# A change to a kernel

A Trainium2 kernel in Tile. Each change is traced through the code before it is run; then its result is given, and at the end why.

## The inputs

From the reference program:

~~~python
D_MODEL = 2048
BATCH = 1
SEQ = 256
DEPTH = 1
GRID_W = 64
HEAD_DIM = 128
NA_HEADS = 8
NA_WIDTH = NA_HEADS * HEAD_DIM
NA_WIN_ROWS = 8
NA_WIN_COLS = 16
DIFF_HEADS = 4
DIFF_QK_DIM = HEAD_DIM
DIFF_V_DIM = 2 * HEAD_DIM
DIFF_QK_WIDTH = DIFF_HEADS * 2 * DIFF_QK_DIM
DIFF_WIDTH = DIFF_HEADS * DIFF_V_DIM
MIX_WIDTH = NA_WIDTH + DIFF_WIDTH
IN_WIDTH = 3 * NA_WIDTH + 2 * DIFF_QK_WIDTH + DIFF_WIDTH
D_FF = -(-8 * D_MODEL // (3 * 256)) * 256
REL_BUCKETS = 32
REL_MAX_DIST = 128
Q_BLOCK = 128
LN_EPS = 1e-5
DEEPNORM_ALPHA = (2.0 * DEPTH) ** 0.25
DEEPNORM_BETA = (8.0 * DEPTH) ** -0.25
kernel_name = "hybrid_natten_diffattn_deepnorm_encoder"
_drawn_inputs = setup_inputs
def setup_inputs(seed: int = 0) -> dict:
    key = jax.random.key(seed)
    ks = jax.random.split(key, 20)
    f32 = jnp.float32
    beta = DEEPNORM_BETA
    col_scale = np.ones((IN_WIDTH,), dtype=np.float32)
    col_scale[2 * NA_WIDTH:3 * NA_WIDTH] = beta
    col_scale[IN_WIDTH - DIFF_WIDTH:] = beta
    w_in = jax.random.normal(ks[1], (DEPTH, D_MODEL, IN_WIDTH), f32) * (D_MODEL ** -0.5) * jnp.asarray(col_scale)
    return {
        'x': jax.random.normal(ks[0], (BATCH, SEQ, D_MODEL), f32),
        'ln_in_g': 1.0 + 0.02 * jax.random.normal(ks[2], (D_MODEL,), f32),
        'ln_in_b': 0.02 * jax.random.normal(ks[3], (D_MODEL,), f32),
        'w_in': w_in,
        'na_rpb': 0.1 * jax.random.normal(ks[4], (DEPTH, NA_HEADS, 2 * NA_WIN_ROWS - 1, 2 * NA_WIN_COLS - 1), f32),
        'lambda_q1': 0.1 * jax.random.normal(ks[5], (DEPTH, DIFF_QK_DIM), f32),
        'lambda_k1': 0.1 * jax.random.normal(ks[6], (DEPTH, DIFF_QK_DIM), f32),
        'lambda_q2': 0.1 * jax.random.normal(ks[7], (DEPTH, DIFF_QK_DIM), f32),
        'lambda_k2': 0.1 * jax.random.normal(ks[8], (DEPTH, DIFF_QK_DIM), f32),
        'diff_subln_g': 1.0 + 0.02 * jax.random.normal(ks[9], (DEPTH, DIFF_V_DIM), f32),
        'rel_bias_table': 0.1 * jax.random.normal(ks[10], (REL_BUCKETS, DIFF_HEADS), f32),
        'w_out': jax.random.normal(ks[11], (DEPTH, MIX_WIDTH, D_MODEL), f32) * (MIX_WIDTH ** -0.5) * beta,
        'ln1_g': 1.0 + 0.02 * jax.random.normal(ks[12], (DEPTH, D_MODEL), f32),
        'ln1_b': 0.02 * jax.random.normal(ks[13], (DEPTH, D_MODEL), f32),
        'w_gate': jax.random.normal(ks[14], (DEPTH, D_MODEL, D_FF), f32) * (D_MODEL ** -0.5) * beta,
        'w_up': jax.random.normal(ks[15], (DEPTH, D_MODEL, D_FF), f32) * (D_MODEL ** -0.5) * beta,
        'w_down': jax.random.normal(ks[16], (DEPTH, D_FF, D_MODEL), f32) * (D_FF ** -0.5) * beta,
        'ln2_g': 1.0 + 0.02 * jax.random.normal(ks[17], (DEPTH, D_MODEL), f32),
        'ln2_b': 0.02 * jax.random.normal(ks[18], (DEPTH, D_MODEL), f32),
    }
def setup_inputs(seed=0):
    import zlib
    import numpy as np
    out = dict(_drawn_inputs(seed))
    spreads = {}
    factors = {'na_rpb': 32.744,
     'lambda_k2': 7.165,
     'diff_subln_g': 22.679,
     'ln1_g': 7.96,
     'ln1_b': 7.7,
     'ln2_g': 7.858,
     'ln2_b': 8.027}
    for name, (base, spread) in spreads.items():
        noise = np.random.default_rng([zlib.crc32(name.encode()), seed]).standard_normal(out[name].shape)
        drawn = base * np.exp(spread * noise) if base else spread * noise
        out[name] = __import__('jax').numpy.asarray(drawn.astype(out[name].dtype))
    for name, factor in factors.items():
        out[name] = (out[name] * factor).astype(out[name].dtype)
    return out
~~~

## The kernel

This version passes the check below. Lines that stand in the diff are not repeated here, as marked.

~~~python
from contextlib import ExitStack
import numpy as np
import concourse.bass as bass
import concourse.tile as tile
from concourse import mybir
from concourse._compat import with_exitstack
F32 = mybir.dt.float32
F32R = mybir.dt.float32r
AF = mybir.ActivationFunctionType
ALU = mybir.AluOpType
AX = mybir.AxisListType
P = 128
S = 256
D = 2048
KT = D // P
DFF = 5632
NFC = DFF // 512
KF = DFF // P
NA_H = 8
DF_H = 4
GW = 64
ALPHA = 2.0 ** 0.25
EPS = 1e-5
# ... lines 24 to 60 stand in the diff
    tmp = ctx.enter_context(tc.tile_pool(name="tmp", bufs=2))
    slab = ctx.enter_context(tc.tile_pool(name="slab", bufs=46))
    dram = ctx.enter_context(tc.tile_pool(name="dram", bufs=1, space=bass.MemoryType.DRAM))
    ps_acc = ctx.enter_context(tc.tile_pool(name="ps_acc", bufs=6, space=bass.MemoryType.PSUM))
    ps_side = ctx.enter_context(tc.tile_pool(name="ps_side", bufs=2, space=bass.MemoryType.PSUM))
    uid = [0]
    def nm(s):
        uid[0] += 1
# ... lines 69 to 76 stand in the diff
    def load_x(t):
        for c in range(4):
            nc.sync.dma_start(chunk(h[t], c), A["x"][0, t * P : (t + 1) * P, c * 512 : (c + 1) * 512])
    def bcast_vec(ap):
        ts = [slot([P, 1024]) for _ in range(2)]
        for i in range(2):
            nc.gpsimd.dma_start(ts[i], ap[:, i * 1024 : (i + 1) * 1024].to_broadcast([P, 1024]))
        return ts
    units = []
    def add_group(name, ks, srcs, lhs):
        for i, k in enumerate(ks):
            units.append(dict(group=name, k=k, first=i == 0, last=i == len(ks) - 1, srcs=srcs, lhs=lhs))
    W_IN = A["w_in"][0]
    W_OUT = A["w_out"][0]
    W_G = A["w_gate"][0]
    W_U = A["w_up"][0]
    W_D = A["w_down"][0]
    hT, mixT, h1T, mid = {}, {}, {}, {}
    for name, off in (("dq", 3072), ("dk", 4096), ("dv", 5120), ("nq", 0), ("nk", 1024), ("nv", 2048)):
        add_group(name, range(KT), [W_IN[:, off : off + 1024]], hT)
    for n in range(2):
        add_group(("o", n), list(range(8, 16)) + list(range(8)), [W_OUT[:, n * 1024 : (n + 1) * 1024]], mixT)
    for c in range(NFC):
        add_group(("f", c), range(KT), [W_G[:, c * 512 : (c + 1) * 512], W_U[:, c * 512 : (c + 1) * 512]], h1T)
    for n in range(2):
        add_group(("d", n), range(KF), [W_D[:, n * 1024 : (n + 1) * 1024]], mid)
    U = len(units)
    raw, wh, wl = {}, {}, {}
    def load(u):
        if u >= U:
            return
        r = slot([P, 1024])
        raw[u] = r
        k, srcs = units[u]["k"], units[u]["srcs"]
        w = 1024 // len(srcs)
        for i, src in enumerate(srcs):
            nc.sync.dma_start(r[:, i * w : (i + 1) * w], src[k * P : (k + 1) * P, :])
    def split_hi(u):
        wh[u] = slot([P, 1024], F32R)
# ... lines 116 to 123 stand in the diff
            split_lo(u)
    acc = {}
# ... lines 126 to 132 stand in the diff
        xl = xl[:, t * P : (t + 1) * P]
        st, sp = un["first"], un["last"]
        hi, lo = wh[u], wl[u]
        nc.tensor.matmul(a0, xh, hi[:, :512], start=st, stop=False)
        nc.tensor.matmul(a1, xh, hi[:, 512:], start=st, stop=False)
        nc.tensor.matmul(a0, xh, lo[:, :512], start=False, stop=False)
        nc.tensor.matmul(a1, xh, lo[:, 512:], start=False, stop=False)
        nc.tensor.matmul(a0, xl, hi[:, :512], start=False, stop=sp)
        nc.tensor.matmul(a1, xl, hi[:, 512:], start=False, stop=sp)
# ... lines 142 to 159 stand in the diff
            stats[key] = small.tile([P, 4, 6], F32, tag="stats", name=nm("stats"))
        nc.vector.bn_stats(stats[key][:, c, :], src)
    def rsqrt(dst, src, mul, post=None):
        nc.gpsimd.tensor_scalar(dst, src, mul, EPS, op0=ALU.mult, op1=ALU.add)
        w = dst.shape[1]
        nc.gpsimd.tensor_tensor(dst, dst, mhalf if w == 1 else mhalf.to_broadcast([P, w]), op=ALU.pow)
        if post is not None:
            nc.gpsimd.tensor_scalar(dst, dst, post, 0.0, op0=ALU.mult, op1=ALU.add)
    def ln_end(key):
        mv[key] = small.tile([P, 2], F32, tag="mv", name=nm("mv"))
        nc.vector.bn_aggr(mv[key], stats[key])
        rstd[key] = small.tile([P, 1], F32, tag="rstd", name=nm("rstd"))
        rsqrt(rstd[key], mv[key][:, 1:2], 1.0)
    def ln_scale(key, y, g):
        nc.vector.scalar_tensor_tensor(y, y, mv[key][:, 0:1], g, op0=ALU.subtract, op1=ALU.mult)
    def ln_shift(key, y, b):
        nc.vector.scalar_tensor_tensor(y, y, rstd[key], b, op0=ALU.mult, op1=ALU.add)
    def new_T(store, tiles, j):
        hi = slot([P, 4, S], F32R)
        lo = slot([P, 4, S], F32R)
        tiles[j] = (hi, lo)
        for i in range(4):
            store[4 * j + i] = (hi[:, i, :], lo[:, i, :])
    def pe_transpose4(nat):
        bk = bank()
# ... lines 185 to 191 stand in the diff
        bv = bk.rearrange("p (a b) -> p a b", b=P)
        hs, ls = hi[:, :, t * P : (t + 1) * P], lo[:, :, t * P : (t + 1) * P]
# ... lines 194 to 222 stand in the diff
    ident = const.tile([P, P], F32, name="ident")
    nc.scalar.dma_start(ident, A["c_ident"])
    load_x(0)
    load(0)
    load(1)
    load_x(1)
    for u in range(2, NPRE):
        load(u)
    mhalf = const.tile([P, 1], F32, name="mhalf")
    nc.gpsimd.memset(mhalf, -0.5)
# ... lines 233 to 240 stand in the diff
    g_in = [slot([P, 1024]) for _ in range(2)]
# ... lines 242 to 248 stand in the diff
    def spread_end(i):
        nc.scalar.copy(chunk(g_in if i < 4 else b_in, i % 4), rows.pop(i))
    ln_chunk(("in", 0), 0, chunk(h[0], 0))
    nc.vector.tensor_tensor(gbl, gbrow, gbh.bitcast(F32), op=ALU.subtract)
    for c in range(1, 4):
        ln_chunk(("in", 0), c, chunk(h[0], c))
    ln_end(("in", 0))
    for c in range(3):
        spread(c)
        spread(4 + c)
    for i in (0, 4, 1, 5, 2, 6):
# ... lines 260 to 287 stand in the diff
    nlam = const.tile([P, 1], F32, name="nlam")
    t5 = []
    def setup():
        onehot = slot([32, 512])
        nc.gpsimd.dma_start(onehot, A["c_onehot"])
        nc.gpsimd.dma_start(rel, A["rel_bias_table"])
        lv = slot([P, 4, P])
        for i, n in enumerate(("lambda_q1", "lambda_k1", "lambda_q2", "lambda_k2")):
            nc.gpsimd.dma_start(lv[:, i, :], A[n].to_broadcast([P, P]))
# ... lines 297 to 310 stand in the diff
                t5[qt],
                bass.AP(tensor=diag_d.tensor, offset=diag_d.offset + qt * P, ap=[[1, P], [512, DF_H], [1, S]]),
            )
        lp = small.tile([P, 2, P], F32, tag="lp", name="lp", bufs=1)
# ... lines 315 to 340 stand in the diff
            nc.vector.tensor_tensor_reduce(
                out=s[:, i, :],
                in0=bk[:, i * S : (i + 1) * S],
                in1=bias[i],
                scale=1.0,
                scalar=-3.0e38,
                op0=ALU.add,
                op1=ALU.max,
# ... lines 349 to 358 stand in the diff
        for kt in range(2):
            for qt in range(2):
                nc.tensor.transpose(
                    out=bk[:, kt * S + qt * P : kt * S + (qt + 1) * P],
# ... lines 363 to 370 stand in the diff
            yield None
        free[what] -= n
    def diff_head(hd):
        while have.get("dq", 0) < 4 or have.get("dk", 0) < 4 or "setup" not in have:
            yield None
# ... lines 376 to 416 stand in the diff
        rs = small.tile([P, 2], F32, tag="rs", name=nm("rs"))
# ... lines 418 to 424 stand in the diff
                nc.tensor.transpose(
                    out=bk[:, half * S + qt * P : half * S + (qt + 1) * P],
                    in_=o[:, qt, half * P : (half + 1) * P],
                    identity=ident,
                )
        j = 2 + hd // 2
        if j not in mixT_tiles:
            new_T(mixT, mixT_tiles, j)
        hi, lo = mixT_tiles[j]
        for half in range(2):
            i = 2 * (hd % 2) + half
            src = bk[:, half * S : (half + 1) * S]
            nc.scalar.activation(hi[:, i, :], src, AF.Copy, scale=subg[:, half : half + 1])
            nc.vector.scalar_tensor_tensor(
                lo[:, i, :], src, subg[:, half : half + 1], hi[:, i, :].bitcast(F32), op0=ALU.mult, op1=ALU.subtract
# ... lines 440 to 451 stand in the diff
                    offset=rpb.offset + hd * 15 * 31 + (7 - qr) * 31 - 48,
                    ap=[[1, GW], [31, 4], [1, GW]],
                ),
            )
# ... lines 456 to 465 stand in the diff
                nb[:, qt, :].rearrange("p (a b) -> p a b", b=GW)[:, :, ::-1],
                cap.rearrange("p (a b) -> p a b", b=GW),
# ... lines 468 to 500 stand in the diff
            new_T(mixT, mixT_tiles, j)
        hi, lo = mixT_tiles[j]
# ... lines 503 to 519 stand in the diff
        if name in ("dq", "dk", "nq", "nk"):
            nat = slot([P, 1024])
# ... lines 522 to 539 stand in the diff
            for i in range(2):
                y = chunk(h[t], 2 * n + i)
                nc.vector.scalar_tensor_tensor(y, y, ALPHA, a[i], op0=ALU.mult, op1=ALU.add)
                ln_chunk(("1", t), 2 * n + i, y)
            if n == 0 and t == 1:
                ln1["g"] = bcast_vec(A["ln1_g"])
# ... lines 546 to 562 stand in the diff
                ln2["g"] = bcast_vec(A["ln2_g"])
                ln2["b"] = bcast_vec(A["ln2_b"])
# ... lines 565 to 571 stand in the diff
        ln_chunk(("2", t), c, y)
# ... lines 573 to 610 stand in the diff
            f = u < NF0 or FFN <= u < FFN + NF1
            yield 0, u, f
# ... lines 613 to 623 stand in the diff
                yield 1, t1, False
                t1 += 1
    def last_steps():
        us = range(U - L2, U)
        for u in us:
            split(u)
            need(1, u)
        for i, a in enumerate(acc[1]):
            sl = slice(i * 512, i * 512 + 512)
            for u in us:
                xh, xl = (x[:, P:] for x in mid[units[u]["k"]])
                nc.tensor.matmul(a, xh, wh[u][:, sl], start=False, stop=False)
# ... lines 636 to 657 stand in the diff
def _constants():
    limits = [8, 12, 16, 23, 32, 46, 64, 91]
    onehot = np.zeros((32, 512), np.float32)
    for i in range(511):
        r = i - 255
        n = abs(r)
        b = n if n < 8 else 7 + sum(n >= x for x in limits)
        onehot[b + (16 if r > 0 else 0), 510 - i] = 1.0
    q = np.arange(128)[:, None] % GW
    k = np.arange(256)[None, :] % GW
    start = np.clip(q - 8, 0, GW - 16)
    cap = np.where((k >= start) & (k < start + 16), np.float32(3e38), np.float32(MASKED)).astype(np.float32)
    return {"c_onehot": onehot, "c_cap": cap, "c_ident": np.eye(128, dtype=np.float32)}
def kernel(**inputs):
    import concourse.bacc as _bacc
    import concourse.tile as _tile
    from concourse import mybir as _mybir
    from concourse.bass_utils import run_bass_kernel_spmd as _run
    nc = _bacc.Bacc("TRN2", target_bir_lowering=False, num_devices=1)
    arrays, args = {}, {}
    given = {name: np.ascontiguousarray(inputs[name]) for name in _INS}
    given["na_rpb"] = np.ascontiguousarray(inputs["na_rpb"][..., ::-1])
    given.update(_constants())
    for name, a in given.items():
        if a.ndim == 1:
            a = a.reshape(1, -1)
        arrays[f"in_{name}_dram"] = a
        args[name] = nc.dram_tensor(f"in_{name}_dram", a.shape, _mybir.dt.from_np(a.dtype), kind="ExternalInput").ap()
    out = nc.dram_tensor("out_0_dram", (1, S, D), F32, kind="ExternalOutput").ap()
    with _tile.TileContext(nc) as tc:
        layer_kernel(tc, args, out)
    r = _run(nc, [arrays], core_ids=[0])
    return r.results[0]["out_0_dram"]
~~~

## The check

Each version is built for the chip and then run in the instruction-level simulator with its race detector on. The run must end, and the outputs must be finite and agree with the reference within bounds. A version can fail by a data race, a semaphore race, a deadlock, NaN or inf, wrong values, a read of memory that it has not written, or a refusal by the build. The simulator fills memory that was never written with NaN and refuses most reads of bytes that still belong to an earlier tile. Tile gives a tile its slot at its first write; tiles of one tag take their slots in the order in which the code first writes them, while other ready work may be reordered; a deadlock over slots is found when the kernel is built.

## Change 1, to the kernel above

~~~diff
--- before.py
+++ after.py
@@ -24,37 +24,141 @@
 LAM_INIT = 0.8 - 0.6 * 1.0
 QSCALE = 128.0 ** -0.5
 MASKED = -1e30
+ALL = slice(None)
+SLACK = 1.6
+BACKLOG = 3.0
+SPARE = 1.5
+URGENT = 3
+class Engine:
+    def __init__(self, timed, engine, name):
+        self.timed, self.engine, self.name = timed, engine, name
+    def __getattr__(self, op):
+        def call(*args, **kw):
+            result = getattr(self.engine, op)(*args, **kw)
+            outs, ins = [], []
+            for i, (key, x) in enumerate([("", x) for x in args] + list(kw.items())):
+                if hasattr(x, "tensor") and hasattr(x, "ap"):
+                    (outs if key in ("out", "accum_out") or (i == 0 and not key) else ins).append(x)
+            self.timed.note(self.name, op, outs, ins)
+            return result
+        return call
+class Timed:
+    LATENCY = dict(pe=0.2, act=0.15, dve=0.13, pool=0.1, dma=1.2)
+    def __init__(self, nc):
+        self.nc = nc
+        self.clock = dict(pe=0.0, act=0.0, dve=0.0, pool=0.0, dma=0.7)
+        self.cells = {}
+        self.tensor = Engine(self, nc.tensor, "pe")
+        self.scalar = Engine(self, nc.scalar, "act")
+        self.vector = Engine(self, nc.vector, "dve")
+        self.gpsimd = Engine(self, nc.gpsimd, "pool")
+        self.sync = Engine(self, nc.sync, "sp")
+    def __getattr__(self, name):
+        return getattr(self.nc, name)
+    def times(self, ap):
+        name, dims = ap.tensor.name, list(ap.ap)
+        if name not in self.cells:
+            self.cells[name] = (np.zeros(64), np.zeros(64))
+        at = np.array([ap.offset % dims[0][0] if dims[0][0] > 0 else 0])
+        for step, num in dims[1:]:
+            at = np.add.outer(at, np.arange(num) * step).ravel()
+        return (*self.cells[name], np.unique(at // 64 % 64))
+    def ready(self, *aps):
+        return max([float(w[c].max()) for w, _, c in map(self.times, aps)], default=0.0)
+    def idle(self, *aps):
+        return max([float(max(w.max(), r.max())) for w, r, _ in map(self.times, aps)], default=0.0)
+    def note(self, name, op, outs, ins):
+        n = max(int(np.prod([c for _, c in list(x.ap)[1:]])) for x in outs + ins)
+        start = self.ready(*ins)
+        for w, r, c in map(self.times, outs):
+            start = max(start, float(r[c].max()), float(w[c].max()) if name != "pe" and op != "dma_start" else 0.0)
+        if op == "dma_start":
+            dims = [c for _, c in list(outs[0].ap)]
+            rows = np.prod(dims[:-1])
+            if name in self.clock:
+                start = self.clock[name] = max(self.clock[name], start) + (1.05 if name == "pool" else 0.1)
+            end = max(self.clock["dma"], start) + float(max(rows * dims[-1] * 4 / 360e3, rows * 0.0026))
+            if name == "pool":
+                end += 2.0
+            name = "dma"
+        else:
+            first = str(ins[0].dtype) if ins else ""
+            wide = any(bass.MemoryType.PSUM in str(getattr(x.tensor, "_space", "")) for x in ins)
+            m = int(np.prod([c for _, c in list(outs[0].ap)[1:]]))
+            if name == "pe":
+                cost = 0.107 if op == "transpose" else m / 2400 * (4 if first.endswith("float32") else 1) + 0.003
+            elif name == "act":
+                cost = 0.1 + n / 1200
+            elif name == "dve":
+                fast = op in ("tensor_scalar", "tensor_copy") and not wide
+                cost = 0.07 + n / (1920 if fast else 960)
+            else:
+                cost = 0.1 + n / 400
+            end = max(self.clock[name], start) + cost
+        self.clock[name] = end
+        for w, r, c in map(self.times, ins):
+            r[c] = np.maximum(r[c], end)
+        for w, r, c in map(self.times, outs):
+            w[c] = end + self.LATENCY[name]
+    def follows(self, tile, last):
+        self.times(tile)[1][:] = self.idle(last)
 class Side:
-    def __init__(self):
-        self.now = 0
+    def __init__(self, nc, banks):
+        self.nc, self.banks = nc, banks
         self.tasks = []
-    def add(self, gen, wait=1, first=False):
-        self.tasks.insert(0 if first else len(self.tasks), [self.now + abs(wait), wait > 0, gen])
-    def run(self):
-        self.now += 1
-        left = {True: 1, False: 2}
+    def add(self, gen, first=False):
+        task = [None, gen]
+        self.tasks.insert(0 if first else len(self.tasks), task)
+    def advance(self, task):
+        try:
+            task[0] = next(task[1])
+        except StopIteration:
+            self.tasks.remove(task)
+    def look(self):
         for task in list(self.tasks):
-            when, kind, gen = task
-            if when > self.now or not left[kind]:
-                continue
-            try:
-                wait = next(gen)
-            except StopIteration:
-                self.tasks.remove(task)
-                left[kind] -= 1
-                continue
-            if wait is not None:
-                left[kind] -= 1
-                task[0], task[1] = self.now + abs(wait), wait > 0
+            if task[0] is None:
+                self.advance(task)
+    def at(self, task):
+        engine, aps = task[0]
+        when = self.nc.ready(*aps)
+        return max(when, self.nc.idle(*self.banks[-2:-1])) if engine == "pe" else when
+    def elementwise(self, now, backlog):
+        for _ in range(4):
+            self.look()
+            done = False
+            for task in list(self.tasks):
+                if task[0] is None or task[0][0] == "pe":
+                    continue
+                clock = self.nc.clock[task[0][0]]
+                if clock < now + backlog and self.at(task) <= max(clock, now):
+                    self.advance(task)
+                    done = True
+            if not done:
+                return
+    def best(self):
+        self.look()
+        stages = [(self.at(t), i) for i, t in enumerate(self.tasks) if t[0] is not None and t[0][0] == "pe"]
+        if not stages:
+            return None, 1e9
+        now = self.nc.clock["pe"]
+        for when, i in stages:
+            if when + SLACK <= now:
+                return self.tasks[i], when
+        when, i = min(stages)
+        return self.tasks[i], when
     def drain_until(self, cond):
-        for _ in range(10000):
+        for _ in range(1000):
+            self.look()
             if cond():
                 return
-            self.run()
+            for task in list(self.tasks):
+                if task[0] is not None:
+                    self.advance(task)
+                    break
         raise RuntimeError("side work does not end")
 @with_exitstack
 def layer_kernel(ctx: ExitStack, tc: tile.TileContext, A: dict, out: bass.AP):
-    nc = tc.nc
+    nc = Timed(tc.nc)
     ctx.enter_context(tc.manual_schedule())
     const = ctx.enter_context(tc.tile_pool(name="const", bufs=1))
     small = ctx.enter_context(tc.tile_pool(name="small", bufs=4))
@@ -69,8 +173,24 @@
         return f"{s}_{uid[0]}"
     def slot(shape, dt=F32):
         return slab.tile(shape, dt, tag="slab", name=nm("sl"))
+    rings = {}
+    def ring(tag, bufs, shape=(P, 2, S), dt=F32):
+        tiles = rings.setdefault(tag, [])
+        tiles.append(tmp.tile(list(shape), dt, tag=tag, name=nm(tag), bufs=bufs))
+        if len(tiles) > bufs:
+            nc.follows(tiles[-1], tiles[-1 - bufs])
+        return tiles[-1]
+    banks, accs = [], []
     def bank():
-        return ps_side.tile([P, 512], F32, tag="side", name=nm("bk"))
+        banks.append(ps_side.tile([P, 512], F32, tag="side", name=nm("bk")))
+        if len(banks) > 2:
+            nc.follows(banks[-1], banks[-3])
+        return banks[-1]
+    def acc_bank():
+        accs.append(ps_acc.tile([P, 512], F32, tag="acc", name=nm("acc")))
+        if len(accs) > 6:
+            nc.follows(accs[-1], accs[-7])
+        return accs[-1]
     h = [[slot([P, 1024]) for _ in range(2)] for _ in range(2)]
     def chunk(ts, c):
         return ts[c // 2][:, (c % 2) * 512 : (c % 2) * 512 + 512]
@@ -116,8 +236,7 @@
         nc.scalar.activation(wh[u], raw[u], AF.Copy)
     def split_lo(u):
         wl[u] = slot([P, 1024], F32R)
-        engine = nc.gpsimd if on_pool(u) else nc.vector
-        engine.tensor_tensor(wl[u], raw[u], wh[u].bitcast(F32), op=ALU.subtract)
+        nc.vector.tensor_tensor(wl[u], raw[u], wh[u].bitcast(F32), op=ALU.subtract)
     def split(u):
         if u not in wh:
             split_hi(u)
@@ -126,7 +245,7 @@
     def mm_step(t, u):
         un = units[u]
         if un["first"]:
-            acc[t] = [ps_acc.tile([P, 512], F32, tag="acc", name=nm("acc")) for _ in range(2)]
+            acc[t] = [acc_bank() for _ in range(2)]
         a0, a1 = acc[t]
         xh, xl = un["lhs"][un["k"]]
         xh = xh[:, t * P : (t + 1) * P]
@@ -142,18 +261,21 @@
     def mm_step32(t, u, lhs):
         un = units[u]
         if un["first"]:
-            acc[t] = [ps_acc.tile([P, 512], F32, tag="acc", name=nm("acc")) for _ in range(2)]
+            acc[t] = [acc_bank() for _ in range(2)]
         for i, a in enumerate(acc[t]):
             nc.tensor.matmul(
                 a, lhs[un["k"]], raw[u][:, i * 512 : (i + 1) * 512], start=un["first"], stop=un["last"]
             )
     FFN = 8 * KT
-    POOL_PARTS = 3
     WARM = 14
-    NF0, NF1, L1, L2 = 8, 6, 5, 6
-    AHEAD, NPRE = 6, 7
-    def on_pool(u):
-        return u < NF0 + 4 and u % 2 == 0 or FFN <= u < FFN + NF1 + 6 and u % 2 == 0
+    NF0 = 8
+    NF1 = 8
+    L1 = 5
+    L2 = 6
+    R0 = 3
+    R1 = 8
+    AHEAD = 6
+    NPRE = 7
     stats, mv, rstd = {}, {}, {}
     def ln_chunk(key, c, src):
         if key not in stats:
@@ -185,7 +307,7 @@
         for i in range(4):
             nc.tensor.transpose(out=bk[:, i * P : (i + 1) * P], in_=nat[:, i * P : (i + 1) * P], identity=ident)
         return bk
-    side = Side()
+    side = Side(nc, banks)
     have = {}
     hT_tiles, h1T_tiles, mid_tiles, mixT_tiles = {}, {}, {}, {}
     def evac_T(bk, hi, lo, t):
@@ -194,29 +316,45 @@
         nc.scalar.activation(hs, bv, AF.Copy)
         nc.vector.tensor_tensor(ls, bv, hs.bitcast(F32), op=ALU.subtract)
     whole = {"in": {}, "1": {}}
-    def ln_stage(key, t, c, g, b, store, tiles, n_whole):
-        if c not in tiles:
-            new_T(store, tiles, c)
-        bk = pe_transpose4(chunk(h[t], c))
-        if c < 3:
-            ln_scale((key, t), chunk(h[t], c + 1), chunk(g, c + 1))
-            ln_shift((key, t), chunk(h[t], c + 1), chunk(b, c + 1))
-        if t == 0 and 4 * c < n_whole:
-            f = tmp.tile([P, 4, P], F32, tag="nb", name=nm("f"))
-            nc.scalar.copy(f, bk.rearrange("p (a b) -> p a b", b=P))
-            hi, lo = tiles[c]
-            nc.gpsimd.tensor_copy(hi[:, :, :P], f)
-            nc.gpsimd.tensor_tensor(lo[:, :, :P], f, hi[:, :, :P].bitcast(F32), op=ALU.subtract)
-            for i in range(4):
-                whole[key][4 * c + i] = f[:, i, :]
-        else:
-            evac_T(bk, *tiles[c], t)
-        have[key, t, c] = 1
-    warm = tmp.tile([P, 512], mybir.dt.bfloat16, tag="s", name="warm", bufs=4)
+    def ln_side(key, t, g, b, store, tiles, n_whole):
+        def apply():
+            for c in range(4):
+                ln_scale((key, t), chunk(h[t], c), chunk(g, c))
+                ln_shift((key, t), chunk(h[t], c), chunk(b, c))
+                have[key, t, c, "norm"] = 1
+                yield "dve", []
+        side.add(apply(), first=True)
+        for c in range(4):
+            while (key, t, c, "norm") not in have:
+                yield None
+            yield "pe", [chunk(h[t], c)]
+            if c not in tiles:
+                new_T(store, tiles, c)
+            bk = pe_transpose4(chunk(h[t], c))
+            if t == 0 and 4 * c < n_whole:
+                f = ring("nb", 2, (P, 4, P))
+                nc.scalar.copy(f, bk.rearrange("p (a b) -> p a b", b=P))
+                for i in range(4):
+                    whole[key][4 * c + i] = f[:, i, :]
+                have[key, "whole", c] = 1
+                side.add(whole_split(key, c, f, tiles[c]))
+            else:
+                evac_T(bk, *tiles[c], t)
+                have[key, t, c] = 1
+    def whole_split(key, c, f, parts):
+        hi, lo = (x[:, :, :P] for x in parts)
+        while (key, 1, 3) not in have:
+            yield None
+        yield "act", [f]
+        nc.scalar.activation(hi, f, AF.Copy)
+        yield "dve", [hi]
+        nc.vector.tensor_tensor(lo, f, hi.bitcast(F32), op=ALU.subtract)
+        have[key, 0, c] = 1
+    warm = ring("s", 4, (P, 512), mybir.dt.bfloat16)
     nc.vector.memset(warm, 0.0)
     tiny = const.tile([P, 1], F32, name="tiny")
     nc.scalar.activation(tiny, warm[:, :1], AF.Identity)
-    gbrow = tmp.tile([P, 512], F32, tag="nb", name="gbrow")
+    gbrow = ring("nb", 2, (P, 512))
     nc.gpsimd.memset(gbrow, 0.0)
     for i, n in enumerate(("ln_in_g", "ln_in_b")):
         nc.scalar.dma_start(gbrow[i * 4 : (i + 1) * 4, :], A[n].rearrange("o (c n) -> (o c) n", n=512))
@@ -233,8 +371,9 @@
     bk = bank()
     for i in range(WARM):
         nc.tensor.matmul(bk, warm[:, :P], warm, start=True, stop=True)
-    gbh = tmp.tile([P, 512], F32R, tag="o", name="gbh")
-    gbl = tmp.tile([P, 512], F32R, tag="o", name="gbl")
+    nc.clock["pe"] *= 2
+    gbh = ring("o", 2, (P, 512), F32R)
+    gbl = ring("o", 2, (P, 512), F32R)
     nc.scalar.activation(gbh, gbrow, AF.Copy)
     pick = const.tile([P, 8], F32R, name="pick")
     nc.scalar.activation(pick, ident[:, :8], AF.Copy)
@@ -242,7 +381,7 @@
     b_in = [slot([P, 1024]) for _ in range(2)]
     rows = {}
     def spread(i):
-        rows[i] = ps_acc.tile([P, 512], F32, tag="acc", name=nm("row"))
+        rows[i] = acc_bank()
         p = pick[:, i : i + 1].to_broadcast([P, P])
         nc.tensor.matmul(rows[i], p, gbh, start=True, stop=False)
         nc.tensor.matmul(rows[i], p, gbl, start=False, stop=True)
@@ -260,28 +399,19 @@
         spread_end(i)
     spread(3)
     spread(7)
-    ln_scale(("in", 0), chunk(h[0], 0), chunk(g_in, 0))
-    ln_shift(("in", 0), chunk(h[0], 0), chunk(b_in, 0))
-    ln_stage("in", 0, 0, g_in, b_in, hT, hT_tiles, NF0)
+    side.add(ln_side("in", 0, g_in, b_in, hT, hT_tiles, NF0))
+    side.look()
     spread_end(3)
     spread_end(7)
-    ln_stage("in", 0, 1, g_in, b_in, hT, hT_tiles, NF0)
-    def ln_in_rest():
-        ln_stage("in", 0, 2, g_in, b_in, hT, hT_tiles, NF0)
-        yield 1
+    def ln_in_second():
         for i in range(4):
+            yield "dve", [chunk(h[1], i)]
             ln_chunk(("in", 1), i, chunk(h[1], i))
         ln_end(("in", 1))
-        ln_stage("in", 0, 3, g_in, b_in, hT, hT_tiles, NF0)
-        yield -1
-        ln_scale(("in", 1), chunk(h[1], 0), chunk(g_in, 0))
-        ln_shift(("in", 1), chunk(h[1], 0), chunk(b_in, 0))
-        yield 1
-        for c in range(4):
-            ln_stage("in", 1, c, g_in, b_in, hT, hT_tiles, NF0)
-            yield 1
-        side.add(setup(), 4)
-    side.add(ln_in_rest(), 1)
+        yield "dve", [mv["in", 1]]
+        yield from ln_side("in", 1, g_in, b_in, hT, hT_tiles, NF0)
+        side.add(setup())
+    side.add(ln_in_second())
     cap = const.tile([P, S], F32, name="cap")
     rel = const.tile([32, DF_H], F32, name="rel")
     subg = const.tile([P, 2], F32, name="subg")
@@ -297,14 +427,14 @@
         with nc.allow_non_contiguous_dma(reason="256 scalars"):
             nc.gpsimd.dma_start(subg, A["diff_subln_g"].rearrange("o (j p) -> p (o j)", p=P))
         nc.gpsimd.dma_start(cap, A["c_cap"])
-        yield 8
+        yield "pe", [rel, onehot]
         bk = bank()
         nc.tensor.matmul(bk[:DF_H, :], rel, onehot, start=True, stop=True)
         diag = small.tile([DF_H, 512], F32, tag="diag", name="diag", bufs=1)
         nc.vector.tensor_copy(diag, bk[:DF_H, :])
         diag_d = dram.tile([DF_H, 512], F32, name="diag_d")
         nc.gpsimd.dma_start(diag_d, diag)
-        yield -4
+        yield "dve", [diag]
         for qt in range(2):
             t5.append(slot([P, DF_H, S]))
             nc.gpsimd.dma_start(
@@ -315,26 +445,37 @@
         nc.vector.tensor_tensor(lp, lv[:, 0:4:2, :], lv[:, 1:4:2, :], op=ALU.mult)
         ls = const.tile([P, 2], F32, name="ls")
         nc.vector.reduce_sum(ls, lp, axis=AX.X)
-        yield -2
+        yield "act", [ls]
         nc.scalar.activation(ls, ls, AF.Exp)
-        yield -2
+        yield "dve", [ls]
         nc.vector.tensor_tensor(nlam, ls[:, 1:2], ls[:, 0:1], op=ALU.subtract)
         nc.vector.tensor_scalar(nlam, nlam, -LAM_INIT, None, op0=ALU.add)
         have["setup"] = 1
     qk = {}
     vt = {}
+    def split_out(dst, src):
+        hi, lo = dst
+        nc.scalar.activation(hi, src, AF.Copy)
+        nc.vector.tensor_tensor(lo, src, hi.bitcast(F32), op=ALU.subtract)
+    def mm3(out, x, y, start=True, stop=True):
+        (xh, xl), (yh, yl) = x, y
+        nc.tensor.matmul(out, xh, yh, start=start, stop=False)
+        nc.tensor.matmul(out, xh, yl, start=False, stop=False)
+        nc.tensor.matmul(out, xl, yh, start=False, stop=stop)
+    def cut(parts, *index):
+        return tuple(x[index] for x in parts)
     def qk_side(name, t, nat):
         for n in range(2):
             if (name, n) not in qk:
-                qk[name, n] = slot([P, 4, S])
-            bk = bank()
-            for i in range(4):
-                nc.tensor.transpose(out=bk[:, i * P : (i + 1) * P], in_=nat[:, n * 512 + i * P : n * 512 + (i + 1) * P], identity=ident)
-            nc.vector.tensor_copy(qk[name, n][:, :, t * P : (t + 1) * P], bk.rearrange("p (a b) -> p a b", b=P))
+                qk[name, n] = (slot([P, 4, S], F32R), slot([P, 4, S], F32R))
+            src = nat[:, n * 512 : (n + 1) * 512]
+            yield "pe", [src]
+            bk = pe_transpose4(src)
+            cols = slice(t * P, (t + 1) * P)
+            split_out(cut(qk[name, n], ALL, ALL, cols), bk.rearrange("p (a b) -> p a b", b=P))
             have[name] = have.get(name, 0) + 1
-            yield 2
     def heads(name, hm):
-        return qk[name, hm // 4][:, hm % 4, :]
+        return cut(qk[name, hm // 4], ALL, hm % 4, ALL)
     def softmax(s, bk, bias, sums):
         mx = small.tile([P, 2], F32, tag="mx", name=nm("mx"), bufs=8)
         for i in range(2):
@@ -349,10 +490,10 @@
                 accum_out=mx[:, i : i + 1],
             )
         nc.vector.tensor_scalar(mx, mx, -1.0, None, op0=ALU.mult)
-        yield -2
+        yield "act", [mx]
         for i in range(2):
             nc.scalar.activation(s[:, i, :], s[:, i, :], AF.Exp, bias=mx[:, i : i + 1], accum_out=sums[:, i : i + 1])
-        yield -2
+        yield "dve", [s, sums]
         nc.vector.reciprocal(sums, sums)
     def probs_T(blocks, dsts):
         bk = bank()
@@ -363,8 +504,8 @@
                     in_=blocks[qt][:, kt * P : (kt + 1) * P],
                     identity=ident,
                 )
-        nc.scalar.copy(dsts[0], bk[:, :S])
-        nc.vector.tensor_copy(dsts[1], bk[:, S:])
+        for kt in range(2):
+            split_out(dsts[kt], bk[:, kt * S : (kt + 1) * S])
     free = dict(s=4, o=2, nb=2)
     def take(what, n):
         while free[what] < n:
@@ -376,41 +517,40 @@
         yield from take("s", 2)
         w = []
         for qt in range(2):
+            yield "pe", [x for n in ("dq", "dk") for m in range(2) for x in heads(n, 2 * hd + m)]
             bk = bank()
             for m in range(2):
-                nc.tensor.matmul(
+                mm3(
                     bk[:, m * S : (m + 1) * S],
-                    heads("dq", 2 * hd + m)[:, qt * P : (qt + 1) * P],
+                    cut(heads("dq", 2 * hd + m), ALL, slice(qt * P, (qt + 1) * P)),
                     heads("dk", 2 * hd + m),
-                    start=True,
-                    stop=True,
                 )
-            s = tmp.tile([P, 2, S], F32, tag="s", name=nm("s"), bufs=4)
+            s = ring("s", 4)
             r = small.tile([P, 2], F32, tag="sums", name=nm("sums"), bufs=8)
             yield from softmax(s, bk, [t5[qt][:, hd, ::-1]] * 2, r)
             nc.vector.tensor_tensor(r[:, 1:2], r[:, 1:2], nlam, op=ALU.mult)
             nc.vector.tensor_scalar(s[:, 1, :], s[:, 1, :], r[:, 1:2], None, op0=ALU.mult)
             nc.vector.scalar_tensor_tensor(s[:, 0, :], s[:, 0, :], r[:, 0:1], s[:, 1, :], op0=ALU.mult, op1=ALU.add)
             w.append(s[:, 0, :])
-            yield 1 if qt == 0 else 3
+        yield "pe", w
         pt = [heads(n, 2 * hd) for n in ("dq", "dk")]
         probs_T(w, pt)
         free["s"] += 2
-        yield 3
         while "dv" not in have or have["dv"] < 2:
             yield None
         yield from take("o", 1)
+        yield "pe", [*pt[0], *pt[1], *vt["dv", 0], *vt["dv", 1]]
         bk = bank()
         for qt in range(2):
             for kt in range(2):
-                nc.tensor.matmul(
+                mm3(
                     bk[:, qt * S : (qt + 1) * S],
-                    pt[kt][:, qt * P : (qt + 1) * P],
-                    vt["dv", kt][:, hd * S : (hd + 1) * S],
+                    cut(pt[kt], ALL, slice(qt * P, (qt + 1) * P)),
+                    cut(vt["dv", kt], ALL, slice(hd * S, (hd + 1) * S)),
                     start=kt == 0,
                     stop=kt == 1,
                 )
-        o = tmp.tile([P, 2, S], F32, tag="o", name=nm("o"))
+        o = ring("o", 2)
         ms = small.tile([P, 2], F32, tag="ms", name=nm("ms"))
         for qt in range(2):
             nc.scalar.activation(o[:, qt, :], bk[:, qt * S : (qt + 1) * S], AF.Square, accum_out=ms[:, qt : qt + 1])
@@ -418,7 +558,7 @@
         rsqrt(rs, ms, 1.0 / S, 1.0 - LAM_INIT)
         for qt in range(2):
             nc.vector.tensor_scalar(o[:, qt, :], bk[:, qt * S : (qt + 1) * S], rs[:, qt : qt + 1], None, op0=ALU.mult)
-        yield 4
+        yield "pe", [o]
         bk = bank()
         for half in range(2):
             for qt in range(2):
@@ -440,12 +580,11 @@
             )
             have["mix", 8 + 2 * hd + half] = 1
         free["o"] += 1
-        yield 1
     rpb = A["na_rpb"]
     def na_bias(hd):
-        nb = tmp.tile([P, 2, S], F32, tag="nb", name=nm("nb"))
+        nb = ring("nb", 2)
         for qr in range(4):
-            nc.sync.dma_start(
+            nc.gpsimd.dma_start(
                 nb[(qr % 2) * GW : (qr % 2 + 1) * GW, qr // 2, :].rearrange("p (a b) -> p a b", b=GW),
                 bass.AP(
                     tensor=rpb.tensor,
@@ -456,10 +595,11 @@
         return nb
     def na_head(hd):
         yield from take("nb", 1)
+        yield "pool", []
         nb = na_bias(hd)
-        yield -6
+        yield "dve", [nb]
         yield from take("s", 1)
-        s = tmp.tile([P, 2, S], F32, tag="s", name=nm("s"), bufs=4)
+        s = ring("s", 4)
         for qt in range(2):
             nc.vector.tensor_tensor(
                 s[:, qt, :].rearrange("p (a b) -> p a b", b=GW),
@@ -468,33 +608,35 @@
                 op=ALU.min,
             )
         free["nb"] += 1
-        yield 1
         while have.get("nq", 0) < 4 or have.get("nk", 0) < 4:
             yield None
+        yield "pe", [*heads("nq", hd), *heads("nk", hd)]
         bk = bank()
         for qt in range(2):
-            nc.tensor.matmul(
+            mm3(
                 bk[:, qt * S : (qt + 1) * S],
-                heads("nq", hd)[:, qt * P : (qt + 1) * P],
+                cut(heads("nq", hd), ALL, slice(qt * P, (qt + 1) * P)),
                 heads("nk", hd),
-                start=True,
-                stop=True,
             )
         r = small.tile([P, 2], F32, tag="sums", name=nm("sums"), bufs=8)
         yield from softmax(s, bk, [s[:, 0, :], s[:, 1, :]], r)
         for qt in range(2):
             nc.vector.tensor_scalar(s[:, qt, :], s[:, qt, :], r[:, qt : qt + 1], None, op0=ALU.mult)
-        yield 3
+        yield "pe", [s]
         pt = [heads(n, hd) for n in ("nq", "nk")]
         probs_T([s[:, 0, :], s[:, 1, :]], pt)
         free["s"] += 1
-        yield 3
         while have.get("nv", 0) < 2:
             yield None
+        yield "pe", [*pt[0], *pt[1], *vt["nv", 0], *vt["nv", 1]]
         bk = bank()
         for kt in range(2):
-            nc.tensor.matmul(
-                bk[:, :S], vt["nv", kt][:, hd * P : (hd + 1) * P], pt[kt], start=kt == 0, stop=kt == 1
+            mm3(
+                bk[:, :S],
+                cut(vt["nv", kt], ALL, slice(hd * P, (hd + 1) * P)),
+                pt[kt],
+                start=kt == 0,
+                stop=kt == 1,
             )
         j = hd // 4
         if j not in mixT_tiles:
@@ -503,17 +645,12 @@
         nc.scalar.activation(hi[:, hd % 4, :], bk[:, :S], AF.Copy)
         nc.vector.tensor_tensor(lo[:, hd % 4, :], bk[:, :S], hi[:, hd % 4, :].bitcast(F32), op=ALU.subtract)
         have["mix", hd] = 1
-        yield 1
     def mid_side(c, t, m):
+        yield "pe", [m]
         hi, lo = mid_tiles[c]
         evac_T(pe_transpose4(m), hi, lo, t)
         have["mid", c, t] = 1
-        yield 1
     ln1 = {}
-    def ln1_side(t):
-        for c in range(4):
-            ln_stage("1", t, c, ln1["g"], ln1["b"], h1T, h1T_tiles, NF1)
-            yield 1
     ln2 = {}
     def group_end(t, name):
         a = acc.pop(t)
@@ -522,18 +659,17 @@
             sc = QSCALE if name[1] == "q" else 1.0
             nc.scalar.activation(nat[:, :512], a[0], AF.Copy, scale=sc)
             nc.vector.tensor_scalar(nat[:, 512:], a[1], sc, None, op0=ALU.mult)
-            side.add(qk_side(name, t, nat), 2, first=True)
+            side.add(qk_side(name, t, nat), first=True)
             if t == 1 and name == "dk":
                 for hd in range(DF_H):
-                    side.add(diff_head(hd), 2 + hd)
-            if t == 1 and name == "nk":
+                    side.add(diff_head(hd))
+            if t == 1 and name == "nq":
                 for hd in range(NA_H):
-                    side.add(na_head(hd), -1 - 2 * hd)
+                    side.add(na_head(hd))
         elif name in ("dv", "nv"):
-            v = slot([P, 1024])
-            vt[name, t] = v
-            nc.scalar.copy(v[:, :512], a[0])
-            nc.vector.tensor_copy(v[:, 512:], a[1])
+            vt[name, t] = (slot([P, 1024], F32R), slot([P, 1024], F32R))
+            for i in range(2):
+                split_out(cut(vt[name, t], ALL, slice(i * 512, (i + 1) * 512)), a[i])
             have[name] = have.get(name, 0) + 1
         elif name[0] == "o":
             n = name[1]
@@ -546,17 +682,15 @@
                 ln1["b"] = bcast_vec(A["ln1_b"])
             if n == 1:
                 ln_end(("1", t))
-                ln_scale(("1", t), chunk(h[t], 0), chunk(ln1["g"], 0))
-                ln_shift(("1", t), chunk(h[t], 0), chunk(ln1["b"], 0))
-                side.add(ln1_side(t), 4, first=True)
+                side.add(ln_side("1", t, ln1["g"], ln1["b"], h1T, h1T_tiles, NF1), first=True)
         elif name[0] == "f":
             c = name[1]
             if c not in mid_tiles:
                 new_T(mid, mid_tiles, c)
-            m = tmp.tile([P, 512], F32, tag="s", name=nm("s"), bufs=4)
+            m = ring("s", 4, (P, 512))
             nc.scalar.activation(m, a[0], AF.Silu)
             nc.vector.tensor_tensor(m, m, a[1], op=ALU.mult)
-            side.add(mid_side(c, t, m), 3)
+            side.add(mid_side(c, t, m))
         else:
             n = name[1]
             if n == 0 and t == 0:
@@ -565,7 +699,7 @@
             for i in range(2):
                 ffn_end(t, 2 * n + i, a[i])
             if n == 1:
-                finish(t)
+                side.add(finish(t))
     def ffn_end(t, c, a):
         y = chunk(h[t], c)
         nc.vector.scalar_tensor_tensor(y, y, ALPHA, a, op0=ALU.mult, op1=ALU.add)
@@ -573,38 +707,23 @@
     def finish(t):
         key = ("2", t)
         ln_end(key)
-        nmr = small.tile([P, 1], F32, tag="nmr", name=nm("nmr"))
-        nc.gpsimd.tensor_tensor(nmr, mv[key][:, 0:1], rstd[key], op=ALU.mult)
-        nc.gpsimd.tensor_scalar(nmr, nmr, -1.0, None, op0=ALU.mult)
-        def parts(i):
-            sl = slice(i * 256 % 1024, i * 256 % 1024 + 256)
-            return [x[i // 4][:, sl] for x in (h[t], ln2["g"], ln2["b"])], slice(i * 256, i * 256 + 256)
-        def store(cols, y):
-            nc.sync.dma_start(out[0, t * P : (t + 1) * P, cols], y)
-        for i in range(POOL_PARTS):
-            (y, g, b), cols = parts(i)
-            nc.scalar.activation(y, y, AF.Identity, scale=rstd[key], bias=nmr)
-            nc.gpsimd.tensor_tensor(y, y, g, op=ALU.mult)
-            nc.gpsimd.tensor_tensor(y, y, b, op=ALU.add)
-        for i in range(POOL_PARTS, 8):
-            (y, g, b), cols = parts(i)
-            ln_scale(key, y, g)
-            ln_shift(key, y, b)
-            store(cols, y)
-        for i in range(POOL_PARTS):
-            (y, g, b), cols = parts(i)
-            nc.scalar.dma_start(out[0, t * P : (t + 1) * P, cols], y)
-    def need(t, u):
-        un = units[u]
-        g, k = un["group"], un["k"]
-        if g in ("dq", "dk", "dv", "nq", "nk", "nv"):
-            side.drain_until(lambda: ("in", t, k // 4) in have)
-        elif g[0] == "o":
-            side.drain_until(lambda: ("mix", k) in have)
-        elif g[0] == "f":
-            side.drain_until(lambda: ("1", t, k // 4) in have)
-        else:
-            side.drain_until(lambda: ("mid", k // 4, t) in have)
+        for c in range(4):
+            y = chunk(h[t], c)
+            ln_scale(key, y, chunk(ln2["g"], c))
+            ln_shift(key, y, chunk(ln2["b"], c))
+            nc.sync.dma_start(out[0, t * P : (t + 1) * P, c * 512 : (c + 1) * 512], y)
+            yield "dve", []
+    def wanted(t, u, whole):
+        g, k = units[u]["group"], units[u]["k"]
+        if g[0] == "o":
+            return "mix", k
+        if g[0] == "d" and isinstance(g, tuple):
+            return "mid", k // 4, t
+        return "in" if u < FFN else "1", "whole" if whole else t, k // 4
+    def possible(t, u, whole):
+        return wanted(t, u, whole) in have
+    def need(t, u, whole=False):
+        side.drain_until(lambda: possible(t, u, whole))
     def steps():
         t1 = 0
         for u in range(U):
@@ -613,11 +732,11 @@
             if f:
                 continue
             if u < FFN - 40:
-                behind = max(1, NF0 - (u - NF0) // 3)
+                behind = max(1, NF0 - (u - NF0) // R0)
             elif u < FFN:
                 behind = max(1, L1 - (FFN - 1 - u) // 3) if u < FFN - 1 else 0
             elif u < U - 30:
-                behind = max(1, NF1 - (u - FFN - NF1) // 8)
+                behind = max(1, NF1 - (u - FFN - NF1) // R1)
             else:
                 behind = max(1, L2 - (U - 1 - u) // 3) if u < U - 1 else 0
             while t1 <= u - behind and t1 < U - L2:
@@ -636,22 +755,42 @@
                 nc.tensor.matmul(a, xh, wl[u][:, sl], start=False, stop=False)
                 nc.tensor.matmul(a, xl, wh[u][:, sl], start=False, stop=u == U - 1)
             ffn_end(1, 2 + i, a)
-        finish(1)
+        for _ in finish(1):
+            pass
+    def operands(t, u, whole):
+        need(t, u, whole)
+        un = units[u]
+        if whole:
+            return [raw[u], lhs_whole(u)[un["k"]]]
+        return [wh[u], wl[u], *(x[:, t * P : (t + 1) * P] for x in un["lhs"][un["k"]])]
+    def lhs_whole(u):
+        return whole["in" if u < FFN else "1"]
     order = list(steps())
     for i, (t, u, f) in enumerate(order):
         if t == 0:
             load(u + NPRE)
-        for _, v, fv in order[i : i + AHEAD]:
-            if not fv:
+        coming = [v for _, v, fv in order[i : i + AHEAD] if not fv and v not in wh]
+        for v in coming:
+            if (0, v, False) in order[i : i + URGENT] or (1, v, False) in order[i : i + URGENT]:
                 split(v)
-        need(t, u)
+        for _ in range(8):
+            now = nc.clock["pe"]
+            side.elementwise(now, BACKLOG)
+            for v in coming:
+                if v not in wh and nc.ready(raw[v]) <= now and max(nc.clock["act"], nc.clock["dve"]) <= now + SPARE:
+                    split(v)
+            task, when = side.best()
+            main = nc.ready(*operands(t, u, f)) if possible(t, u, f) else 1e9
+            if task is None or (when + SLACK > now and when + SLACK > main):
+                break
+            side.advance(task)
+        aps = operands(t, u, f)
         if f:
-            mm_step32(t, u, whole["in" if u < FFN else "1"])
+            mm_step32(t, u, lhs_whole(u))
         else:
             mm_step(t, u)
         if units[u]["last"]:
             group_end(t, units[u]["group"])
-        side.run()
     last_steps()
 _INS = ['x', 'ln_in_g', 'ln_in_b', 'w_in', 'na_rpb', 'lambda_q1', 'lambda_k1', 'lambda_q2', 'lambda_k2',
         'diff_subln_g', 'rel_bias_table', 'w_out', 'ln1_g', 'ln1_b', 'w_gate', 'w_up', 'w_down', 'ln2_g', 'ln2_b']
~~~

### Trace

1. Hunks in order.
- `Engine`/`Timed` wrap `nc`, forward each op, and keep model clocks.
- `Side` becomes a clock-driven task list: `look`, `elementwise`, `best`, `drain_until`.
- `ring`, `bank` and `acc_bank` keep tags s/o/nb, side (2 banks) and acc (6 banks).
- `split_lo` moves to the vector engine; NF1 goes from 6 to 8.
- `ln_side`/`whole_split` replace `ln_stage`.
- `qk` and `vt` become F32R hi/lo pairs, with products through `mm3`.
- `na_bias` DMAs move to gpsimd, and the heads start after nq.
- `finish` becomes a generator with a vector path only. t=0 is queued by `side.add(finish(t))`; t=1 is run by `for _ in finish(1): pass`.
- The main loop drives the side tasks; `side.run()` is gone.

2. Does the wrapper alter an instruction? `result = getattr(self.engine, op)(*args, **kw)` forwards arguments unchanged. `note` sees at least one output for each op: `memset(warm, 0.0)` gives outs=[warm] and ins=[], and `ready` has `default=0.0`. `dma_start` on "sp" skips the clock test and becomes "dma", which is a key of both dictionaries. Nothing on the chip changes here.

3. Are the `mm3` accumulations sound? The scores use two column regions of one bank. Region 0 runs start, middle, stop. Region 1's start then clears only has_written bits of the bank, not data, as the Trainium skill's PSUM page says. Region 0 is already complete by then. For the output with qt, kt: kt=0 starts, kt=1 passes start=False, and qt=1 opens only after qt=0 has ended. The sums are right.

4. Operands of the splits: `split_out` has one PSUM source and one SBUF source on the vector engine, which is legal. `heads` returns [P,256] pairs, and `cut(..., slice(qt*P,...))` gives 128 stationary columns. `probs_T` overwrites heads dq/dk `2*hd` after both qt score stages have read them. The F32R tiles are written as F32R by activation and by subtraction.

5. Do the have keys match? `have[key, "whole", c]` matches `wanted` with whole=True. Units 0..7 need c=0,1, and those are the `4*c < 8` tiles. Unit 16 with k=0 needs ("in",0,0), set by `whole_split` after ("in",1,3). Unit (1,0) at u=8 has already required t=1. The `isinstance(g, tuple)` test keeps "dq" out of the mid branch.

6. Slab count, 46 slots of 4 KiB. Steady weights with lag b take about 12+2b.
- u=16, b=6: 24 + h 4 + hT 8 + nat 1 + dq 4 + setup 4 = 45.
- u=95: 14 + 4 + 8 + nq/nk 8 + nv 4 + diff mixT 4 = 42.
- f10, b=1: 14 + 4 + h1T 8 + mid 20 = 46, the same total that the old layout gave with AHEAD 6.

At nq's end (u=63) the total would pass 46 only if all the diff heads were unfinished. The dv end is 16 units (about 42 us) earlier and the heads' score stages start at u=31, so they should be through. This stays a modelled risk, not a finding.

7. Ring tags: diff heads take 2 of s and na heads 1, each released at `probs_T`. The f-group tiles `m` come two per 16 units and their `mid_side` follows soon. For nb, f0/f1 come after gbrow, whose last reader is emitted earlier. No cycle appears.

8. Are all side tasks emitted before the program ends? The old kernel called `finish(0)` directly in `group_end`. The new one does `side.add(finish(t))`, with task[0]=None. The steps after (0,U-1) follow from `behind`: at U-2 it is 6, so t1 reaches U-8. At U-1 it is 0 and t1 is bounded by `t1 < U - L2`, so exactly one step follows: (1,U-7). Then comes `last_steps()`, and the function ends.

9. What does that one step advance? Let T be the PE clock after (0,U-1).
- a0 is ready at about T-0.02.
- First `ffn_end`: the 512-wide vector op costs 0.07+0.533=0.603, giving T+0.59. bn_stats starts after 0.13 and ends at T+1.32.
- Second `ffn_end`: T+1.92, then T+2.66.

In the step, `elementwise` calls `look`, which runs `finish` to its first yield. bn_aggr ends at about T+2.89, and pool rsqrt makes rstd ready near T+3.42. ln_scale of chunk 0 ends at T+3.62 and ln_shift at T+4.35. One store, columns 0..511, is emitted, and the task holds ("dve", []).

10. The gate is `if clock < now + backlog`, with now=T and BACKLOG=3.0. T+4.35 is not below T+3.0, and a vector clock already behind would only be later. So `advance` is not called. `done` is False and `elementwise` returns. `best` considers only "pe" stages, finds none and returns `None, 1e9`, so the loop breaks. No PE side work exists to move `now`: the mid tasks ended before group d0 consumed them.

11. Can something later pick the task up? `operands` and `need(1, u)` in `last_steps` call `drain_until`. It runs `look`, which touches only tasks whose task[0] is None, and then returns because `("mid", 9 or 10, 1)` is already in have. The `advance` loop below is never reached. `for _ in finish(1): pass` runs a different generator. After it the printed text goes to `_INS`, with no final drain. Chunks 1..3 of `finish(0)` are therefore never emitted.

12. Effect: `out[0, 0:128, 512:2048]` has no store at all. Output DRAM never written is NaN in the simulator. Nothing on the chip reads these bytes, so no read refusal precedes it; the finiteness test of the output meets them.

13. Weighing: the slot risk at u=63 is only possible, while the dropped tail of `finish(0)` follows from the printed constants with a margin of over 1 us. The build should succeed and the run should end. Forecast: the output comes back with NaN in rows 0..127, columns from 512 on.

Verdict before the run: it produces NaN or inf (chance of passing: 10 in 100).

### Result

The version produced NaN or inf.

~~~text
output 0 (1, 256, 2048): relative error nan (under 2e-2 is asked for); farthest at (0, 0, 512): nan for 1.6641837358474731; 196608 of 524288 elements are not finite
~~~

## Trying a fix

Steps 8 to 12 found it: 196608 is 128 rows times the 1536 columns from 512 on, and (0, 0, 512) is the first element left unstored. The repair must exhaust the queued `finish(0)`; draining `side.tasks` before `last_steps()` also covers any other leftover task.

~~~diff
--- before.py
+++ after.py
@@ -792,4 +792,5 @@
         if units[u]["last"]:
             group_end(t, units[u]["group"])
+    side.drain_until(lambda: not side.tasks)
     last_steps()
 _INS = ['x', 'ln_in_g', 'ln_in_b', 'w_in', 'na_rpb', 'lambda_q1', 'lambda_k1', 'lambda_q2', 'lambda_k2',
~~~

`drain_until` advances `finish(0)` through chunks 1 to 3 until its generator ends, so the remaining stores of rows 0 to 127 are emitted. The drain takes no slab slot or bank, and the few resumptions left are far under 1000. A task waiting on a key never set would raise, but the earlier groups consumed every such key. The nan relative error could hide wrong finite values; that risk is small. Chance of passing: 91 in 100.

The patched version passed the check.

The run confirms that exhausting the queued task supplies the missing stores; the patched version was not run on a chip. The patch cures the fault and keeps the change's clock-driven queue. It gives up the clock gate for this tail alone, which is now emitted ahead of the final step's vector work. A drain after the call of `last_steps()` would also emit the stores, as the code reads, but no run tested it.

## Why change 1 failed

A generator emits instructions only as far as it is advanced, and Tile can schedule nothing that was never emitted; the rule follows from the Python code of `finish` and `Side`. Before the change, `group_end` called `finish(t)` directly, so every store was emitted there and then. A chip would be harmed too (not run): no instruction writes those output bytes, so they would keep whatever they held.

The trace in hindsight. The trace's forecast was right. Steps 8 to 11 decided it: one step left after the task is queued, one chunk emitted, the 3.0 gate closed, and no final drain. The modelled times of step 9 hold on a recount.

Two side remarks of step 6 are false. The first: "the heads' score stages start at u=31". At u=31 `behind` is 1, so t1 reaches only 30; `side.add(diff_head(hd))` needs t == 1 at the end of dk, which comes at u=32. The second: "would pass 46 only if all the diff heads were unfinished". Heads 0 and 1 share their tiles of `qk`, and all four heads share those of `vt` and `t5`. So the end of head 0 alone frees no slab slot, while its `new_T` takes two, and the total is then higher than with all the heads unfinished.

Step 6's slot doubt rested on modelled release times. The failing version's run ended with an output, so no slot deadlock stopped its build; the patched version keeps that layout and passed.

To carry over. When a change turns a direct call into a queued generator that a modelled clock advances, count the scheduler turns left after the last task is queued, and look for a drain of all tasks before the program ends.
